# A change to a kernel

A Trainium2 kernel in Tile for eight cores. Each change is traced through the code before it is run; then its result is given, and at the end why.

## The inputs

From the reference program:

~~~python
D_MODEL = 2048
BATCH = 1
SEQ = 256
DEPTH = 2
CHUNK = 64
Q_BLOCK = 128
SB_HEADS = 6
SB_HEAD_DIM = 128
SB_WIDTH = SB_HEADS * SB_HEAD_DIM
SSM_WIDTH = D_MODEL // 4
SSM_GROUP = 16
SSM_GROUPS = SSM_WIDTH // SSM_GROUP
SSM_STATE = 64
DSA_HEADS = 6
DSA_HEAD_DIM = 128
DSA_WIDTH = DSA_HEADS * DSA_HEAD_DIM
IDX_HEADS = 16
IDX_DIM = 64
DSA_MAX_TOPK = 256
REL_BUCKETS = 32
REL_MAX_DIST = 128
D_MIX = SB_WIDTH + SSM_WIDTH + DSA_WIDTH
D_FF = 5504
CONV_WIDTH = 3
N_MOD = 6
LN_EPS = 1e-5
DEEPNORM_ALPHA = (2 * DEPTH) ** 0.25
DEEPNORM_BETA = (8 * DEPTH) ** -0.25
IN_SIZES = (SB_WIDTH, SB_WIDTH, SB_WIDTH, SSM_WIDTH, DSA_WIDTH, DSA_WIDTH, DSA_WIDTH,
            IDX_HEADS * IDX_DIM, IDX_DIM, IDX_HEADS)
IN_COLS = sum(IN_SIZES)
IN_SPLIT_POINTS = tuple(int(s) for s in np.cumsum(IN_SIZES)[:-1])
kernel_name = "hybrid_sb_s5_dsa_deepnorm_adaln_trunk"
~~~

The reference program's inputs, by name, type and shape, before any split over the cores:

~~~text
x: bfloat16 [1, 256, 2048]
c: bfloat16 [1, 2048]
w_ada: bfloat16 [2, 2048, 12288]
b_ada: bfloat16 [2, 12288]
w_in: bfloat16 [2, 2048, 6224]
w_out: bfloat16 [2, 2048, 2048]
ssm_a_re: bfloat16 [2, 32, 64]
ssm_a_im: bfloat16 [2, 32, 64]
ssm_log_dt: bfloat16 [2, 32]
ssm_b_re: bfloat16 [2, 32, 64, 16]
ssm_b_im: bfloat16 [2, 32, 64, 16]
ssm_c_re: bfloat16 [2, 32, 16, 64]
ssm_c_im: bfloat16 [2, 32, 16, 64]
ssm_d: bfloat16 [2, 32, 16]
w_glu: bfloat16 [2, 512, 512]
b_glu: bfloat16 [2, 512]
rel_bias: bfloat16 [32, 6]
ln1_g: bfloat16 [2, 2048]
ln1_b: bfloat16 [2, 2048]
w_up: bfloat16 [2, 2048, 11008]
conv_w: bfloat16 [2, 3, 11008]
conv_b: bfloat16 [2, 11008]
w_down: bfloat16 [2, 5504, 2048]
ln2_g: bfloat16 [2, 2048]
ln2_b: bfloat16 [2, 2048]
~~~

## The kernel

This version passes the check below. Parts that the changes do not touch are left out, as marked.

~~~python
import math
from itertools import islice
import ml_dtypes
import numpy as np
import concourse.bass as bass
from concourse import mybir
BF = mybir.dt.bfloat16
F32 = mybir.dt.float32
AF = mybir.ActivationFunctionType
OP = mybir.AluOpType
AX = mybir.AxisListType
SYNC = mybir.DependencyInfo(mybir.DependencyClass.Sync, mybir.DependencyReason.DATA)
P = 128
T = 256
D = 2048
KT = 16
NFF = 688
NEG = -1e30
ALPHA = 4.0 ** 0.25
SC = 128 ** -0.5
EPS = 1e-5
MAGIC = 12582912.0
CORE = ("core_a", "core_b", "hbm")
GROUPS = [list(range(8))]
Q_OFF = dict(sbq=0, sbk=768, sbv=1536, ssm=2304, dq=2816, dk=3584, dv=4352, iq=5120, ik=6144, iw=6208)
# ... lines 26 to 39 left out
def _bucket(rel):
    n = abs(rel)
    b = n if n < 8 else 8 + sum(n >= x for x in (12, 16, 23, 32, 46, 64, 91))
    return b + (16 if rel > 0 else 0)
def _consts():
# ... lines 45 to 56 left out
    tau = np.tile(np.arange(T, dtype=np.float32)[None], (P, 1))
# ... lines 58 to 80 left out
def kernel(tc, ins, outs):
# ... lines 82 to 89 left out
    def within(v, hi):
        return nc.s_assert_within(v, 0, hi, skip_runtime_bounds_check_because="the core index is in range(8)")
    head = within(pid - (pid >= 6) - (pid >= 7) * (pid - 6), 5)
    isx = pid >= 6
    bias_scr = nc.dram_tensor("bias_scr", [P, 511], BF)
    def coll(out, in_, stream, **pat):
        with tc.collective(replica_groups=GROUPS, shared_outs=[out], sems=1, stream=stream) as cc:
            inc = cc.remote_dma_broadcast_einops(out, in_, remote_sem=cc.sems[0], **pat)
            cc.wait_inc(cc.sems[0], inc, acquire=[out])
    with (
        tc.sbuf_pool(name="cst", bufs=1) as cst,
        tc.sbuf_pool(name="wts", bufs=1) as wp,
        tc.sbuf_pool(name="work", bufs=1) as wk,
        tc.psum_pool(name="ps", bufs=1) as psp,
        nc.allow_non_contiguous_dma(reason="small parameter loads"),
    ):
        def psum(shape=(P, 512), dtype=F32, tag="mm", name="psmm"):
            return psp.tile(list(shape), dtype, tag=tag, bufs=4 if tag == "mm" else 2, name=name)
        def ptr(shape, dtype=BF):
            return psp.tile(list(shape), dtype, tag="tr", bufs=2, name="pstr")
        def tt(o, a, b, op, eng=dve):
            eng.tensor_tensor(o, a, b, op)
        c16 = cst.tile([16, 128], BF, name="c16")
        sp.dma_start(out=c16[:], in_=ins["c"][0].rearrange("(k p) -> k p", p=128))
        rbc = cst.tile([32, 1], BF, name="rbc")
        pool.dma_start(out=rbc[:], in_=ins["rel_bias"][:, bass.ds(head, 1)])
        pc = cst.tile([P, 513], F32, name="pc")
        own = cst.tile([P, P], BF, name="own")
        cb = cst.tile([P, 1280], BF, name="cb")
        act.dma_start(out=cb[:], in_=cb_d[:, :])
        barow = cst.tile([12, 256], BF, name="barow")
        act.dma_start(out=barow[:], in_=ins["b_ada"][:, :].rearrange("l (m f) -> (l m) f", m=6)[:, bass.ds(pid * 256, 256)])
        ident, negu, negones = cb[:, 0:128], cb[:, 128:256], cb[:, 256:384]
        sbneg, onehot = cb[:, 384:768], cb[0:32, 768:1279]
        NB = 12
        chain = []
        def wdma(out, in_):
            i = sp.dma_start(out=out, in_=in_)
            if len(chain) >= 4:
                tc.add_manual_dep(i.ins, chain[-4].ins.name, SYNC, reason="bounded weight prefetch")
            chain.append(i)
        def cols(dst, src, off, n):
            parts = 4 if n >= 256 else 2
            kk = KT // parts
            for h in range(parts):
                wdma(dst[:, h * kk:(h + 1) * kk, :], src[h * kk * P:(h + 1) * kk * P, bass.ds(off, n)].rearrange("(k p) f -> p k f", p=P))
        def ld_ada(t, l, m):
            cols(t[:, :, 0:256], ins["w_ada"][l], pid * 256 + m * D, 256)
        def ld_win0(t, l):
            cols(t[:, :, 0:64], ins["w_in"][l], pid * 64 + Q_OFF["ssm"], 64)
            cols(t[:, :, 64:128], ins["w_in"][l], Q_OFF["ik"], 64)
        def ld_winq(t, l, half):
            for j, nm in enumerate((("dq", "dk"), ("sbq", "sbk"))[half]):
                base = Q_OFF[nm]
                off = pid * 128 + base + isx * (Q_OFF["iq"] + 128 * (2 * half + j) - base - 768) + (pid >= 7) * 384
                cols(t[:, :, 128 * j:128 * j + 128], ins["w_in"][l], within(off, 6208 - 128), 128)
        def ld_winv(t, l):
            cols(t[:, :, 0:128], ins["w_in"][l], head * 128 + Q_OFF["sbv"], 128)
            cols(t[:, :, 128:256], ins["w_in"][l], head * 128 + Q_OFF["dv"], 128)
            cols(t[:, :, 256:272], ins["w_in"][l], Q_OFF["iw"], 16)
        def ld_wout(t, l, i):
            f = t[:].rearrange("p k f -> p (k f)")
            if i == 0:
                wdma(out=f[:, 0:D], in_=ins["w_out"][l, bass.ds(head * 128, 128), :])
                wdma(out=f[:, D:2 * D], in_=ins["w_out"][l, bass.ds(head * 128 + 1280, 128), :])
            else:
                wdma(out=f[0:64, 0:D], in_=ins["w_out"][l, bass.ds(pid * 64 + 768, 64), :])
        def ld_wup(t, l, i):
            src = ins["w_up"][l]
            if i < 4:
                cols(t[:, :, 0:256], src, pid * NFF + (i // 2) * 256 + (i % 2) * 5504, 256)
            elif i == 4:
                cols(t[:, :, 0:128], src, pid * NFF + 512, 128)
                cols(t[:, :, 128:256], src, pid * NFF + 512 + 5504, 128)
            else:
                cols(t[:, :, 0:48], src, pid * NFF + 640, 48)
                cols(t[:, :, 48:112], src, pid * NFF + 6128, 64)
        def ld_wdn(t, l, i):
            f = t[:].rearrange("p k f -> p (k f)")
            src = ins["w_down"][l]
            for j in range(2):
                k = 2 * i + j
                n = P if k < 5 else 48
                wdma(out=f[0:n, j * D:(j + 1) * D], in_=src[k * P:k * P + n, :])
        dskb = cst.tile([64, 4], BF, name="dskb")
        wglu = cst.tile([64, 2, 8, 64], BF, name="wglu")
        flag, adm = pc[:, 0:1], pc[0:16, 1:513].rearrange("p (m t) -> p m t", m=2)
        lnrow = cst.tile([P, P], BF, name="lnrow")
        xob = cst.tile([P, 2, T], BF, name="xob")
        cwT = [None, None]
        allrows = [{}, {}]
        def ld_mix():
            sp.dma_start(out=own[:], in_=own_d[bass.ds(pid, 1), :, :].rearrange("o p f -> (o p) f"))
            sp.dma_start(out=pc[:], in_=pc_d[bass.ds(pid, 1), :, :].rearrange("o p f -> (o p) f"))
            sp.dma_start(out=dskb[:, 0:2], in_=ins["ssm_d"].rearrange("l g h -> (g h) l"))
            sp.dma_start(out=dskb[:, 2:4], in_=ins["b_glu"].rearrange("l f -> f l"))
            for l in range(2):
                sp.dma_start(out=wglu[:, l], in_=ins["w_glu"][l].rearrange("(r p) f -> p r f", p=64))
        def ld_ln(l):
            if l == 0:
                for t, nm in enumerate(("ln1_g", "ln1_b", "ln2_g", "ln2_b")):
                    sp.dma_start(out=lnrow[t * 32:(t + 1) * 32, :], in_=ins[nm][:, :].rearrange("l (k p) -> (l k) p", p=P))
                xv = ins["x"][0].rearrange("(m t) (q f) -> q m t f", m=2, q=8)
                for m in range(2):
                    sp.dma_start(out=xob[:, m, :], in_=xv[:, m, bass.ds(pid * 16, 16), :])
            for nm in ("ln1_g", "ln1_b", "ln2_g", "ln2_b"):
                t = cst.tile([P, T], BF, name=f"{nm}_{l}r")
                sp.dma_start(out=t[:], in_=bass.AP(ins[nm], l * D, [[T, 8], [0, 16], [1, T]]))
                allrows[l][nm] = t
        def ld_conv(l):
            cw = wk.tile([4, 11 * P], BF, tag=f"recv{l}", name=f"cw{l}")
            pool.memset(cw[:, 1328:1408], 0.0)
            for dst, off, n in ((0, 0, 640), (640, 5504, 640), (1280, 640, 48), (1344, 6144, 48)):
                sp.dma_start(out=cw[0:3, dst:dst + n], in_=ins["conv_w"][l][:, bass.ds(pid * NFF + off, n)])
                sp.dma_start(out=cw[3:4, dst:dst + n], in_=ins["conv_b"][l:l + 1, bass.ds(pid * NFF + off, n)])
            cwT[l] = cw
        hooks = {("win", 0, 3): (ld_mix,), ("wout", 0, 1): (lambda: ld_ln(0), lambda: ld_conv(0), lambda: ld_conv(1)), ("wup", 0, 5): (lambda: ld_ln(1),)}
        stream = []
        for l in range(2):
            if l == 0:
                stream += [(("ada", 0, m), ld_ada, (0, m)) for m in (0, 1)]
            stream += [(("win", l, 0), ld_win0, (l,)), (("win", l, 1), ld_winq, (l, 0)), (("win", l, 2), ld_winq, (l, 1)), (("win", l, 3), ld_winv, (l,))]
            stream += [(("ada", l, m), ld_ada, (l, m)) for m in (2, 3, 4, 5)]
            stream += [(("wout", l, i), ld_wout, (l, i)) for i in range(2)]
            if l == 0:
                stream += [(("ada", 1, m), ld_ada, (1, m)) for m in (0, 1)]
            stream += [(("wup", l, i), ld_wup, (l, i)) for i in range(6)]
            stream += [(("wdn", l, i), ld_wdn, (l, i)) for i in range(3)]
        W = {}
        pos = dict(next=0, done=0)
        def fill(limit=99):
            while pos["next"] < min(len(stream), pos["done"] + NB, limit):
                key, fn, args = stream[pos["next"]]
                W[key] = wp.tile([P, KT, 272], BF, tag="w", bufs=NB, name="w_" + "_".join(map(str, key)))
                fn(W[key], *args)
                for h in hooks.get(key, ()):
                    h()
                pos["next"] += 1
        def done(*key):
            assert stream[pos["done"]][0] == key, (stream[pos["done"]][0], key)
            pos["done"] += 1
            fill()
        fill(2)
        xin = [wk.tile([P, D], BF, tag=f"recv{m}", name=f"xin{m}") for m in range(2)]
        for m in range(2):
            wdma(xin[m][:], ins["x"][0, m * P:(m + 1) * P, :])
        fill()
        cf = cst.tile([P, 572], F32, name="cf")
        act.dma_start(out=cf[:], in_=cf_d[:, :])
        identf, bo, tau, sel16 = cf[:, 0:128], cf[:, 128:256], cf[:, 256:512], cf[:, 512:528]
        hmask, bmb, bmc = cf[:, 528:560].rearrange("p (r h) -> p r h", r=2), cf[:, 560:568], cf[0:64, 568:572]
        a_re = cst.tile([P, 4], BF, name="a_re")
        a_im = cst.tile([P, 4], BF, name="a_im")
        ldt = cst.tile([P, 4], BF, name="ldt")
        pool.dma_start(out=a_re[:], in_=ins["ssm_a_re"].rearrange("l (i g) p -> (g p) (l i)", i=2))
        pool.dma_start(out=a_im[:], in_=ins["ssm_a_im"].rearrange("l (i g) p -> (g p) (l i)", i=2))
        for g in range(2):
            src = ins["ssm_log_dt"]
            pool.dma_start(
                out=ldt[64 * g:64 * g + 64, :],
                in_=src[:, :].rearrange("l (i g) -> g (l i)", g=2)[g:g + 1, :].to_broadcast([64, 4]),
            )
        b_re = cst.tile([P, 4, 16], BF, name="b_re")
        b_im = cst.tile([P, 4, 16], BF, name="b_im")
        pool.dma_start(out=b_re[:], in_=ins["ssm_b_re"].rearrange("l (i g) p h -> (g p) (l i) h", i=2))
        pool.dma_start(out=b_im[:], in_=ins["ssm_b_im"].rearrange("l (i g) p h -> (g p) (l i) h", i=2))
        c_re = cst.tile([64, 2, 64], BF, name="c_re")
        c_im = cst.tile([64, 2, 64], BF, name="c_im")
        pool.dma_start(out=c_re[:], in_=ins["ssm_c_re"].rearrange("l g h p -> (g h) l p"))
        pool.dma_start(out=c_im[:], in_=ins["ssm_c_im"].rearrange("l g h p -> (g h) l p"))
        eps_t = cst.tile([P, 1], F32, name="eps_t")
        dve.memset(eps_t[:], EPS)
        mhalf = cst.tile([P, 1], F32, name="mhalf")
# ... lines 263 to 265 left out
        cond = cst.tile([P, KT], BF, name="cond")
        csg = cst.tile([P, KT], F32, name="csg")
# ... lines 268 to 273 left out
        ba = cst.tile([P, 2, 12], F32, name="ba")
        dve.tensor_copy(ba[:], bap[:])
        modn = {l: cst.tile([P, 6, KT], F32, name=f"modn{l}") for l in range(2)}
        def ada(l, ms, stream):
            n = len(ms)
            ps = ptr([P, n * 2], F32)
            for i, m in enumerate(ms):
                w = W["ada", l, m]
                for j in range(2):
                    for k in range(KT):
                        pe.matmul(ps[:, 2 * i + j:2 * i + j + 1], lhsT=w[:, k, j * P:(j + 1) * P], rhs=cond[:, k:k + 1],
                                  start=(k == 0), stop=(k == KT - 1))
                done("ada", l, m)
            loc = cst.tile([P, n, 2], F32, name=f"mloc{l}{ms[0]}")
            dve.tensor_tensor(
                loc[:], ps[:].rearrange("p (m j) -> p m j", j=2),
                ba[:, :, l * 6 + ms[0]:l * 6 + ms[0] + n].rearrange("p j m -> p m j"), OP.add)
            allm = cst.tile([P, 8, n * 2], F32, name=f"mall{l}{ms[0]}")
            coll(allm[:], loc[:].rearrange("p m j -> p (m j)"), stream, repeat="R p f -> S p R f")
            for i, m in enumerate(ms):
                dve.tensor_scalar(
                    modn[l][:, m, :].rearrange("p (r j) -> p r j", j=2), allm[:, :, 2 * i:2 * i + 2],
                    0.0 if m in (0, 3) else 1.0, None, OP.add)
        ada(0, [0, 1], "ada")
        u0 = [wk.tile([P, KT, P], BF, tag=f"ug{m}", name=f"u0{m}") for m in range(2)]
        xT = [wk.tile([P, KT, P], BF, tag=f"part{m}", name=f"xT{m}") for m in range(2)]
# ... lines 300 to 314 left out
        def ct(name, shape=(P, 4)):
            return cst.tile(list(shape), F32, name=name)
# ... lines 317 to 323 left out
        cosT = cst.tile([P, 4, T], BF, name="cosT")
        sinT = cst.tile([P, 4, T], BF, name="sinT")
        ab_re, ab_im = ct("s_abre"), ct("s_abim")
        TWO_PI = 6.2831845
        for li in range(4):
            ph = wk.tile([P, T], F32, tag=f"r{li % 2}", name="ph")
            dve.tensor_scalar(ph[:], tau, th[:, li:li + 1], None, OP.mult)
            for dst, one, shift in ((sinT, ab_im, 0.0), (cosT, ab_re, 0.25)):
                src = ph
                if shift:
                    src = wk.tile([P, T], F32, tag=f"sq{li % 2}", name="ph2")
                    dve.tensor_scalar(src[:], ph[:], shift, None, OP.add)
                rn = wk.tile([P, T], F32, tag=f"rl{li % 2}", name="rn")
# ... lines 337 to 356 left out
        bb = [cst.tile([P, 4, 16], F32, name=f"bb{r}") for r in range(2)]
        t16 = cst.tile([P, 4, 16], F32, name="t16")
# ... lines 359 to 366 left out
        bbT = cst.tile([64, 2, 2, 2, P], BF, name="bbT")
        cT = cst.tile([P, 2, 2, 3, 64], BF, name="cT")
        def ssm_setup(l):
            pb = ptr([64, 4, P])
            for r in range(2):
                bm = wk.tile([P, 2, 4, 16], BF, tag="bm", bufs=2, name="bm")
                for i in range(2):
                    tt(bm[:, i], bb[r][:, 2 * l + i, :].unsqueeze(1).to_broadcast([P, 4, 16]),
                       bmb[:, 4 * i:4 * i + 4].unsqueeze(2).to_broadcast([P, 4, 16]), OP.mult)
                    pe.transpose(pb[:, 2 * r + i, :], bm[:, i].rearrange("p g h -> p (g h)"), ident)
            dve.tensor_copy(bbT[:, l].rearrange("p r i f -> p (r i) f"), pb[:])
            pcx = ptr([P, 4, 64])
            for r, csrc in enumerate((c_re, c_im)):
                cm = wk.tile([64, 4, 64], BF, tag="cm", bufs=2, name="cm")
                tt(cm[:], csrc[:, l, :].unsqueeze(1).to_broadcast([64, 4, 64]),
                   bmc.unsqueeze(2).to_broadcast([64, 4, 64]), OP.mult)
                for i in range(2):
                    pe.transpose(pcx[:, 2 * r + i, :], cm[:, 2 * i:2 * i + 2, :].rearrange("p h f -> p (h f)"), ident[0:64, 0:64])
            dve.tensor_copy(cT[:, l, :, 0, :], pcx[:, 0:2, :])
            dve.tensor_scalar(cT[:, l, :, 1, :], pcx[:, 0:2, :], -1.0, None, OP.mult)
            dve.tensor_scalar(cT[:, l, :, 2, :], pcx[:, 2:4, :], -1.0, None, OP.mult)
        dsk = cst.tile([64, 4], F32, name="dsk")
# ... lines 389 to 391 left out
        for l in range(2):
            mt = cst.tile([P, 2, P], F32, name=f"magt{l}")
# ... lines 394 to 397 left out
        rbias = cst.tile([P, 2, T], BF, name="rbias")
        def bias_setup():
            rb32 = cst.tile([32, P], BF, name="rb32")
            dve.tensor_copy(rb32[:], rbc[:].to_broadcast([32, P]))
            bvp = psum()
            pe.matmul(bvp[:, 0:511], lhsT=rb32[:], rhs=onehot, start=True, stop=True)
            bv = wk.tile([P, 512], BF, tag="r0", name="bv")[:, 0:511]
            dve.tensor_copy(bv[:], bvp[:, 0:511])
            pool.dma_start(out=bias_scr[:, :], in_=bv[:])
            for qb in range(2):
                pool.dma_start(out=rbias[:, qb, :], in_=bass.AP(bias_scr, 255 - 128 * qb, [[510, P], [1, T]]))
        def conv_setup(l):
            pt = ptr([P, 11, 4])
            for i in range(11):
                pe.transpose(pt[:, i, :], cwT[l][:, i * P:(i + 1) * P], ident[0:4, 0:4])
            ctile = cst.tile([P, 11, 4], F32, name=f"cwT{l}")
            dve.tensor_copy(ctile[:], pt[:])
            dve.tensor_scalar(ctile[:, 5:10], ctile[:, 5:10], 0.5, None, OP.mult)
            dve.tensor_scalar(ctile[64:112, 10], ctile[64:112, 10], 0.5, None, OP.mult)
            cwT[l] = ctile
        lnT = cst.tile([P, 4, 2, KT], F32, name="lnT")
        def ln_setup():
            lnp = ptr([P, P])
            pe.transpose(lnp[:], lnrow[:], ident)
            dve.tensor_copy(lnT[:].rearrange("p t l k -> p (t l k)"), lnp[:])
        class U0:
            def __init__(self, t):
                self.t = t
            def natural(self, m):
                pass
            def rhs(self, k):
                return self.t[:, k, :]
            lhs = rhs
        class UG:
            def __init__(self, t):
                self.t = t
            def rhs(self, k):
                return self.t[:, :, (k % 2) * 8 + k // 2, :]
            def natural(self, m):
                self.n = wk.tile([P, KT, 8, 16], BF, tag=f"part{m}", name="unat")
                dve.tensor_copy(self.n[:].rearrange("p k r a -> p r k a"), self.t[:])
            def lhs(self, k):
                return self.n[:, (k % 2) * 8 + k // 2].rearrange("p r a -> p (r a)")
        def gate_rows(l, mod, name):
            g = wk.tile([P, 2, 8, 16], F32, tag="gexp", name="gexp")
            dve.tensor_copy(g[:], modn[l][:, mod, :].rearrange("p (q j) -> p j q", j=2).unsqueeze(3).to_broadcast([P, 2, 8, 16]))
            ps = psum([P, T])
            for j in range(2):
                pe.matmul(ps[:, j * P:(j + 1) * P], lhsT=g[:, j].rearrange("p q t -> p (q t)"), rhs=identf,
                          start=(j == 0), stop=(j == 1), skip_group_check=True)
            t = wk.tile([P, T], F32, tag=name, name=name)
            act.copy(t[:], ps[:])
            return t
        def mod_scale(l, sc_m, sh_m, gsl, bsl, name):
            s = wk.tile([P, KT], F32, tag="ms", bufs=2, name=f"s{name}")
            t = wk.tile([P, KT], F32, tag="mt", bufs=2, name=f"t{name}")
            sv = s[:].rearrange("p (j q) -> p j q", j=2)
            tv = t[:].rearrange("p (j q) -> p j q", j=2)
            nat = lambda ap: ap.rearrange("p (q j) -> p j q", j=2)
            sc, sh = nat(modn[l][:, sc_m, :]), nat(modn[l][:, sh_m, :])
            dve.tensor_tensor(sv, nat(gsl), sc, OP.mult)
            dve.tensor_tensor(tv, nat(bsl), sc, OP.mult)
            dve.tensor_tensor(tv, tv, sh, OP.add)
            return s, t
        mm = lambda o, a, b, st, sp_: pe.matmul(o, lhsT=a, rhs=b, start=st, stop=sp_, skip_group_check=True)
        W2 = lambda key, l, i, c0, n: W[key, l, i // 2][:].rearrange("p k f -> p (k f)")[:, (i % 2) * D + c0:(i % 2) * D + c0 + n]
        def proj(m, lhs_list, w, box):
            part = wk.tile([P, 8, T], BF, tag=f"part{m}", name=f"part{m}")
            n = len(lhs_list)
            pss = [psum() for _ in range(4)]
            for i, (lf, kk) in enumerate(lhs_list):
                if i < n - 2:
                    for q in range(4):
                        pe.matmul(pss[q][:], lhsT=lf, rhs=w(i, q * 512, 512)[0:kk, :], start=(i == 0), stop=False)
                    yield
            for q in range(4):
                for i in (n - 2, n - 1):
                    lf, kk = lhs_list[i]
                    pe.matmul(pss[q][:], lhsT=lf, rhs=w(i, q * 512, 512)[0:kk, :], start=(i == 0), stop=(i == n - 1))
                dst = part[:, 2 * q:2 * q + 2, :].rearrange("p b f -> p (b f)")
                if q % 2:
                    act.copy(dst, pss[q][:])
                else:
                    dve.tensor_copy(dst, pss[q][:])
            yield
            recv = wk.tile([P, 8, T], BF, tag=f"recv{m}", name=f"recv{m}")
            coll(recv[:], part[:], f"rs{m}", rearrange="R (S a) b c -> S (b a) R c")
            box["recv"] = recv
            yield
        def norm(m, box, gate, xa_m, s_t, t_t, grow, brow, last):
            recv = box["recv"]
            r = wk.tile([P, T], F32, tag=f"r{m}", name="r")
            st = wk.tile([P, 2], F32, tag="st", bufs=2, name="st")
            ps = psum([P, T])
            for R in range(8):
                pe.matmul(ps[:], lhsT=ident, rhs=recv[:, R, :], start=(R == 0), stop=(R == 7))
            dve.tensor_tensor(r[:], ps[:], gate[:], OP.mult)
            dve.scalar_tensor_tensor(r[:], xa_m, ALPHA, r[:], OP.mult, OP.add, accum_out=st[:, 0:1])
            sq = wk.tile([P, T], F32, tag=f"sq{m}", name="sq")
            act.activation(sq[:], r[:], AF.Square, accum_out=st[:, 1:2])
            yield
            pst = ptr([P, 2], F32)
            pe.matmul(pst[:], lhsT=bo, rhs=st[:], start=True, stop=True)
            sm = wk.tile([P, 4], F32, tag="sm", bufs=2, name="sm")
            dve.tensor_copy(sm[:, 0:2], pst[:])
            dve.scalar_tensor_tensor(sm[:, 2:3], sm[:, 0:1], sm[:, 0:1], sm[:, 1:2], OP.mult, OP.subtract)
            dve.tensor_scalar(sm[:, 3:4], sm[:, 2:3], -1.0, EPS, OP.mult, OP.add)
            pool.tensor_tensor(sm[:, 3:4], sm[:, 3:4], mhalf[:], OP.pow)
            if not last:
                nb = wk.tile([P, T], BF, tag=f"nb{m}", name="nb")
                dve.tensor_scalar(nb[:], r[:], sm[:, 0:1], sm[:, 3:4], OP.subtract, OP.mult)
                yield
                tp = ptr([P, 2, P])
                for j in range(2):
                    pe.transpose(tp[:, j, :], nb[:, j * P:(j + 1) * P], ident)
                um = wk.tile([P, KT, 16], F32, tag=f"sq{m}", name="um")
                tt(um[:], tp[:].rearrange("p j (q t) -> p (j q) t", q=8), s_t[:].unsqueeze(2).to_broadcast([P, KT, 16]), OP.mult)
                ub = wk.tile([P, KT, 16], BF, tag=f"ub{m}", name="ub")
                tt(ub[:], um[:], t_t[:].unsqueeze(2).to_broadcast([P, KT, 16]), OP.add)
                ug = wk.tile([P, 8, KT, 16], BF, tag=f"ug{m}", name="ug")
                coll(ug[:].rearrange("p r k t -> p r (k t)"), ub[:].rearrange("p k t -> p (k t)"), f"ag{m}", repeat="R p f -> S p R f")
                box["u"] = UG(ug)
                yield
                nx = wk.tile([P, T], F32, tag=f"xa{m}", bufs=2, name="xa")
                dve.tensor_scalar(nx[:], r[:], sm[:, 0:1], sm[:, 3:4], OP.subtract, OP.mult)
                tt(nx[:], nx[:], grow[:], OP.mult)
                tt(nx[:], nx[:], brow[:], OP.add)
                box["x"] = nx[:]
                yield
                return
            nf = wk.tile([P, T], F32, tag=f"sq{m}", name="nf")
            dve.tensor_scalar(nf[:], r[:], sm[:, 0:1], sm[:, 3:4], OP.subtract, OP.mult)
            tt(nf[:], nf[:], grow[:], OP.mult)
            yo = wk.tile([P, T], BF, tag=f"nb{m}", name="yo")
            tt(yo[:], nf[:], brow[:], OP.add)
            fin = wk.tile([P, 8, T], BF, tag=f"ug{m}", name="fin")
            coll(fin[:], yo[:], f"ag{m}", repeat="R p f -> S p R f")
            ov = outs[0][0].rearrange("(m r a) (q f) -> m q a r f", m=2, r=8, q=8)
            for q in range(8):
                (sp, act)[q % 2].dma_start(out=ov[m, q], in_=fin[q * 16:q * 16 + 16])
        xa = [xob[:, m, :] for m in range(2)]
        hf = lambda m: slice(m * P, (m + 1) * P)
        def step(g, n=1):
            for _ in range(n):
                next(g, None)
        def fin(*gs):
            gs = list(gs)
            while gs:
                for g in list(gs):
                    try:
                        next(g)
                    except StopIteration:
                        gs.remove(g)
        order = tc.manual_schedule(engines={mybir.EngineType.PE})
        order.__enter__()
        U = [U0(u0[0]), U0(u0[1])]
        prev = None
        for l in range(2):
            rows = allrows[l]
            us = wk.tile([64, T], BF, name="us")
            kx = wk.tile([P, T], BF, name="kx")
            tb = wk.tile([P, 4, T], BF, name="tb")
            vn = wk.tile([P, 2, 256], BF, name="vn")
            iw = wk.tile([P, 2, 16], BF, name="iw")
            sbo = wk.tile([P, T], BF, name="sbo")
            dso = wk.tile([P, T], BF, name="dso")
            so = wk.tile([64, T], BF, name="so")
            carry = []
            st8 = [dict(), dict()]
            def qblocks(m):
                pb = psum([P, 4, P])
                for b in range(4):
                    for k in range(KT):
                        pe.matmul(pb[:, b, :], lhsT=W["win", l, 1 + b // 2][:, k, P * (b % 2):P * (b % 2) + P], rhs=U[m].rhs(k),
                                  start=(k == 0), stop=(k == KT - 1))
                    if b < 3:
                        yield
                qs = wk.tile([P, 8, 4, 16], BF, tag="qs", bufs=2, name="qs")
                dve.tensor_copy(qs[:, :, 0:2], pb[:, 0:2].rearrange("p b (s a) -> p s b a", a=16))
                act.copy(qs[:, :, 2:4], pb[:, 2:4].rearrange("p b (s a) -> p s b a", a=16))
                qr = wk.tile([P, 8, 64], BF, tag="qr", bufs=2, name="qr")
# ... lines 579 to 583 left out
            def keys(m):
                p5 = psum([P, P])
                for k in range(KT):
                    pe.matmul(p5[:], lhsT=W["win", l, 0][:, k, 0:128], rhs=U[m].rhs(k), start=(k == 0), stop=(k == KT - 1))
                act.copy(us[:, hf(m)], p5[0:64, :])
                act.copy(kx[64:128, hf(m)], p5[64:128, :])
                dve.tensor_copy(kx[0:64, hf(m)], p5[64:128, :])
                yield
            def values(m):
                U[m].natural(m)
                pv = psum([P, 272])
                for k in range(KT):
                    pe.matmul(pv[:], lhsT=U[m].lhs(k), rhs=W["win", l, 3][:, k, :], start=(k == 0), stop=(k == KT - 1))
                act.copy(iw[:, m, :], pv[:, 256:272])
                act.copy(vn[:, m, :], pv[:, 0:256])
                yield
            def scores(m):
                n = P * (m + 1)
                pw = ptr([P, 16], F32)
                pe.matmul(pw[:], lhsT=own[:], rhs=iw[:, m, :], start=True, stop=True)
                wm = wk.tile([P, 2, 16], F32, tag="wm", bufs=2, name="wm")
                tt(wm[:], hmask, pw[:].unsqueeze(1).to_broadcast([P, 2, 16]), OP.mult)
                wsel = wk.tile([P, 2], F32, tag="wsel", bufs=2, name="wsel")
                dve.reduce_sum(wsel[:], wm[:], AX.X)
                selw = wk.tile([P, 2, 16], F32, tag="selw", bufs=2, name="selw")
# ... lines 609 to 611 left out
                for par in range(2):
                    ks = slice(64 * par, 64 * par + 64)
                    psx = psum([P, n])
                    for R in range(2):
                        pe.matmul(psx[64 * R:64 * R + 64, :], lhsT=qr[ks, 6 + R, :], rhs=kx[ks, 0:n], start=True, stop=True, skip_group_check=True)
                    t = wk.tile([P, n], F32, tag=f"rl{par}", name="rl")
                    if par:
# ... lines 619 to 622 left out
                yield
                sc_ps = psum([16, n], name="scps")
                for par in range(2):
                    pe.matmul(sc_ps[:], lhsT=selw[:, par, :], rhs=rl[par][:], start=(par == 0), stop=(par == 1))
                work = wk.tile([16, n], F32, tag="work", name="work")
                tt(work[:], sc_ps[:], adm[:, m, 0:n], OP.add)
                yield
                for _ in range(8):
                    m8 = wk.tile([16, 8], F32, tag="m8", bufs=2, name="m8")
# ... lines 632 to 634 left out
                nm = wk.tile([16, n], BF, tag="nm", name="nm")
                dve.tensor_scalar(nm[:], work[:], -2.5e38, NEG, OP.is_gt, OP.mult)
                nmask = wk.tile([P, n], BF, tag=f"nmask{m}", name="nmask")
# ... lines 638 to 640 left out
            def ssm(m):
                pbu = psum([P, 2, 2, P])
                for r in range(2):
                    for i in range(2):
                        mm(pbu[:, r, i, :], bbT[:, l, r, i, :], us[:, hf(m)], r + i == 0, r + i == 2)
                bu = wk.tile([P, 2, 2, P], BF, tag="bu", name="bu")
                act.copy(bu[:], pbu[:])
                yield
                cs, sn = cosT[:, 2 * l:2 * l + 2, hf(m)], sinT[:, 2 * l:2 * l + 2, hf(m)]
                st_ = lambda nm: wk.tile([P, 2, P], BF, tag=nm, name=nm)
                x1, x2, x3, x4 = st_("sx1"), st_("sx2"), st_("sx3"), st_("sx4")
                tt(x1[:], bu[:, 0], cs, OP.mult)
                tt(x2[:], bu[:, 1], sn, OP.mult)
                tt(x1[:], x1[:], x2[:], OP.add)
                tt(x3[:], bu[:, 1], cs, OP.mult)
                tt(x4[:], bu[:, 0], sn, OP.mult)
                tt(x3[:], x3[:], x4[:], OP.subtract)
                g = [wk.tile([P, 2, P], BF, tag=f"sg{r}", bufs=2, name="sg") for r in range(2)]
                for r, x in enumerate((x1, x3)):
                    if m:
                        c = wk.tile([P, 2], F32, tag="sc", bufs=2, name="sc")
                        tt(c[:], carry[r][:, :, P - 1], mag[:, 2 * l:2 * l + 2], OP.mult)
                        tt(x[:, :, 0], x[:, :, 0], c[:], OP.add)
                    dve.tensor_tensor_scan(g[r][:].rearrange("p i t -> p (i t)"), magt[l][:].rearrange("p i t -> p (i t)"),
                                           x[:].rearrange("p i t -> p (i t)"), 0.0, OP.mult, OP.add)
                    yield
                carry[:] = g
                h1, h2, h3, h4 = st_("sx2"), st_("sx4"), st_("sx1"), st_("sx3")
                tt(h1[:], g[0][:], cs, OP.mult)
                tt(h2[:], g[1][:], sn, OP.mult)
                tt(h3[:], g[0][:], sn, OP.mult)
                tt(h4[:], g[1][:], cs, OP.mult)
                yield
                yp = psum([64, P], name="yp")
                for i in range(2):
                    for t, v in ((h1, 0), (h2, 1), (h3, 2), (h4, 2)):
                        pe.matmul(yp[:], lhsT=cT[:, l, i, v, :], rhs=t[:, i, :], start=(i == 0 and t is h1), stop=(i == 1 and t is h4))
                ys = wk.tile([64, P], F32, tag="ys", name="ys")
                dve.scalar_tensor_tensor(ys[:], us[:, hf(m)], dsk[:, l:l + 1], yp[:], OP.mult, OP.add)
                y2 = wk.tile([64, P], F32, tag="y2", name="y2")
                act.activation(y2[:], ys[:], AF.Square)
                yield
                dve.tensor_scalar(y2[:], y2[:], 0.044715, 1.0, OP.mult, OP.add)
                tt(y2[:], y2[:], ys[:], OP.mult)
                act.activation(y2[:], y2[:], AF.Tanh, scale=0.7978845608028654)
                yield
                dve.tensor_scalar(y2[:], y2[:], 0.5, 0.5, OP.mult, OP.add)
                yg = wk.tile([64, P], BF, tag="yg", bufs=2, name="yg")
                tt(yg[:], y2[:], ys[:], OP.mult)
                yall = wk.tile([64, 8, P], BF, tag="yall", bufs=2, name="yall")
                coll(yall[:], yg[:], f"ssm{m}", repeat="R p f -> S p R f")
                yield
                gp = psum([64, P], name="gp")
                for R in range(8):
                    pe.matmul(gp[:], lhsT=wglu[:, l, R, :], rhs=yall[:, R, :], start=(R == 0), stop=(R == 7))
                sg = wk.tile([64, P], F32, tag="y2", name="sgl")
                act.activation(sg[:], gp[:], AF.Tanh, scale=0.5, bias=dsk[:, 2 + l:3 + l])
                dve.tensor_scalar(sg[:], sg[:], 0.5, 0.5, OP.mult, OP.add)
                tt(so[:, hf(m)], sg[:], yg[:], OP.mult)
                yield
            def stick(m):
                n = P * (m + 1)
                sbq, sbk = tb[:, 2, hf(m)], tb[:, 3, :]
                z = psum([P, n], tag="at")
                for kb in range(m + 1):
                    mm(z[:, hf(kb)], sbk[:, hf(kb)], sbq, kb == 0, False)
                mm(z[:], ident, sbneg[:, 0:128] if m == 0 else sbneg[:, 128:384], False, True)
                az = wk.tile([P, n], F32, tag="az", name="az")
                act.activation(az[:], z[:], AF.Abs)
                act.activation(az[:], az[:], AF.Exp, scale=-1.0)
                act.activation(az[:], az[:], AF.Ln, bias=1.0)
                spl = wk.tile([P, n], BF, tag="spl", name="spl")
                dve.scalar_tensor_tensor(spl[:], z[:], 0.0, az[:], OP.max, OP.add)
                yield
                mm(z[:], negu, spl[:], False, m == 0)
                if m:
                    mm(z[:, 0:128], negones, spl[:, 128:256], False, True)
                wt = wk.tile([P, n], BF, tag="wt", name="wt")
                act.activation(wt[:], z[:], AF.Exp)
                yield
                osb = psum([P, P])
                for kb in range(m + 1):
                    mm(osb[:], vn[:, kb, 0:128], wt[:, hf(kb)], kb == 0, kb == m)
                act.activation(sbo[:, hf(m)], osb[:], AF.Identity, scale=flag)
                yield
            def sparse(m):
                n = P * (m + 1)
                dq, dk = tb[:, 0, hf(m)], tb[:, 1, 0:n]
                lg = psum([P, n], tag="at")
                mm(lg[:], dq, dk, True, False)
                mm(lg[:], ident, rbias[:, m, 0:n], False, False)
                mm(lg[:], ident, st8[m]["nmask"][:], False, True)
                sx = wk.tile([P, 4], F32, tag="sx", bufs=2, name="sx")
                dve.reduce_max(sx[:, 0:1], lg[:], AX.X, negate=True)
                pn = wk.tile([P, n], BF, tag="pn", name="pn")
                act.activation(pn[:], lg[:], AF.Exp, bias=sx[:, 0:1], accum_out=sx[:, 1:2])
                dve.reciprocal(sx[:, 2:3], sx[:, 1:2])
                dve.tensor_scalar(pn[:], pn[:], sx[:, 2:3], flag, OP.mult, OP.mult)
                yield
                pT = ptr([P, n])
                for kb in range(m + 1):
                    pe.transpose(pT[:, hf(kb)], pn[:, hf(kb)], ident)
                pts = wk.tile([P, n], BF, tag="pts", name="pts")
                dve.tensor_copy(pts[:], pT[:])
                yield
                od = psum([P, P])
                for kb in range(m + 1):
                    mm(od[:], vn[:, kb, 128:256], pts[:, hf(kb)], kb == 0, kb == m)
                act.copy(dso[:, hf(m)], od[:])
                yield
            def outp(m, box):
                lst = [(sbo[:, hf(m)], P), (so[:, hf(m)], 64), (dso[:, hf(m)], P)]
                return proj(m, lst, lambda i, c0, n: W2("wout", l, (0, 2, 1)[i], c0, n), box)
            hT = wk.tile([P, 6, T], BF, tag="hT", name="hT")
            tails = wk.tile([P, 11, 2], F32, tag="tails", name="tails")
            dve.memset(tails[:], 0.0)
            def up(m, UF):
                def conv(key, col, i, np_):
                    ps = psum([P, P + 2])
                    for k in range(KT):
                        pe.matmul(ps[0:np_, 2:P + 2], lhsT=W["wup", l, key][:, k, col:col + np_], rhs=UF.rhs(k), start=(k == 0), stop=(k == KT - 1))
                    dve.tensor_copy(ps[0:np_, 0:2], tails[0:np_, i, :])
                    dst = wk.tile([P, P], F32, tag="cv", bufs=4, name="cv")
                    w = lambda j: cwT[l][0:np_, i, j:j + 1]
                    act.activation(dst[0:np_, :], ps[0:np_, 2:P + 2], AF.Identity, scale=w(2), bias=w(3))
                    dve.scalar_tensor_tensor(dst[0:np_, :], ps[0:np_, 1:P + 1], w(1), dst[0:np_, :], OP.mult, OP.add)
                    dve.scalar_tensor_tensor(dst[0:np_, :], ps[0:np_, 0:P], w(0), dst[0:np_, :], OP.mult, OP.add)
                    if m == 0:
                        act.copy(tails[0:np_, i, :], ps[0:np_, P:P + 2])
                    return dst
                for i in (5, 0, 1, 2, 3, 4):
                    np_ = P if i < 5 else 48
                    if i < 4:
                        cg = conv(2 * (i // 2), P * (i % 2), i, P)
                        cv = conv(2 * (i // 2) + 1, P * (i % 2), 5 + i, P)
                    elif i == 4:
                        cg, cv = conv(4, 0, 4, P), conv(4, P, 9, P)
                    else:
                        cg = conv(5, 0, 10, 112)
                        cv = wk.tile([P, P], F32, tag="cv", bufs=4, name="cvl")
                        dve.tensor_copy(cv[0:48, :], cg[64:112, :])
                    sg = wk.tile([P, P], F32, tag="sgf", bufs=2, name="sgf")
                    act.activation(sg[0:np_, :], cg[0:np_, :], AF.Tanh, scale=0.5)
                    dve.scalar_tensor_tensor(sg[0:np_, :], sg[0:np_, :], 1.0, cg[0:np_, :], OP.add, OP.mult)
                    tt(hT[0:np_, i, hf(m)], sg[0:np_, :], cv[0:np_, :], OP.mult)
                    yield
            def down(m, box):
                ks = (5, 0, 1, 2, 3, 4)
                lst = [(hT[0:(P if i < 5 else 48), i, hf(m)], P if i < 5 else 48) for i in ks]
                return proj(m, lst, lambda i, c0, n: W2("wdn", l, ks[i], c0, n), box)
            q = [qblocks(m) for m in range(2)]
            ix = [scores(m) for m in range(2)]
            sm_ = [ssm(m) for m in range(2)]
            sb = [stick(m) for m in range(2)]
            ds = [sparse(m) for m in range(2)]
            if l == 0:
                for b in range(2):
                    for m in range(2):
                        step(q[m], 2)
                ssm_setup(0)
                fin(keys(0))
                fin(keys(1))
                step(sm_[0], 4)
                bias_setup()
                fin(values(0))
                step(ix[0])
                fin(values(1))
                step(ix[0])
                step(sb[0])
                step(sm_[1], 1)
                fin(ix[0], islice(sm_[0], 3))
                step(ix[1], 2)
                step(sb[0], 2)
                step(sm_[1], 4)
                ln_setup()
                conv_setup(0)
                conv_setup(1)
                ssm_setup(1)
            else:
                step(q[0], 2)
                step(prev)
                step(q[0])
                step(prev)
                step(q[0])
                fin(keys(0))
                fin(prev)
                U[1] = box2[1]["u"]
                xa[1] = box2[1]["x"]
                fin(values(0))
                step(sm_[0], 4)
                step(sb[0])
                step(ix[0], 4)
                fin(q[1])
                fin(islice(ix[0], 2), islice(sm_[0], 3))
                fin(keys(1))
                fin(ix[0])
                step(sm_[1], 4)
                fin(values(1))
                step(sb[0], 2)
                step(sm_[0])
                step(ix[1], 2)
            for i in range(4):
                done("win", l, i)
            if l == 1:
                ada(l, [2, 3, 4, 5], "ada")
            fin(islice(ix[1], 2), islice(sm_[1], 3))
            step(sb[1])
            fin(islice(ix[1], 1), sm_[0])
            fin(islice(ix[1], 3), ds[0])
            box1 = [dict(act=True), {}]
            box2 = [{}, {}]
            fin(outp(0, box1[0]))
            step(sb[1], 2)
            fin(ix[1])
            if l == 0:
                ada(l, [2, 3, 4, 5], "ada")
            gate_m = gate_rows(l, 2, "gate_m")
            gate_f = gate_rows(l, 5, "gate_f")
            s1, t1 = mod_scale(l, 4, 3, lnT[:, 0, l, :], lnT[:, 1, l, :], "f")
            ln1 = [norm(m, box1[m], gate_m, xa[m], s1, t1, rows["ln1_g"], rows["ln1_b"], False) for m in range(2)]
            fin(ln1[0])
            fin(sm_[1])
            fin(ds[1])
            fin(outp(1, box1[1]))
            done("wout", l, 0)
            done("wout", l, 1)
            u0_ = up(0, box1[0]["u"])
            step(u0_, 2)
            step(ln1[1])
            step(u0_, 1)
            step(ln1[1])
            step(u0_, 1)
            fin(ln1[1])
            fin(u0_)
            xa = [box1[0]["x"], box1[1]["x"]]
            fin(down(0, box2[0]))
            if l == 0:
                ada(1, [0, 1], "ada")
                s2, t2 = mod_scale(1, 1, 0, lnT[:, 2, 0, :], lnT[:, 3, 0, :], "m")
            else:
                s2 = t2 = None
            ln2 = [norm(m, box2[m], gate_f, xa[m], s2, t2, rows["ln2_g"], rows["ln2_b"], l == 1) for m in range(2)]
            u1_ = up(1, box1[1]["u"])
            step(u1_, 2)
            step(ln2[0])
            step(u1_, 1)
            step(ln2[0])
            step(u1_, 1)
            fin(ln2[0])
            fin(u1_)
            for i in range(6):
                done("wup", l, i)
            fin(down(1, box2[1]))
            for i in range(3):
                done("wdn", l, i)
            if l == 0:
                U = [box2[0]["u"], None]
                xa = [box2[0]["x"], None]
                prev = ln2[1]
            else:
                fin(ln2[1])
        order.__exit__(None, None, None)
~~~

## The check

Each version is built for the chip and then run in the instruction-level simulator with its race detector on. The run must end, and the outputs must be finite and agree with the reference within bounds. A version can fail by a data race, a semaphore race, a deadlock, NaN or inf, wrong values, a read of memory that it has not written, or a refusal by the build. The simulator fills memory that was never written with NaN and refuses most reads of bytes that still belong to an earlier tile. Tile gives a tile its slot at its first write; tiles of one tag take their slots in the order in which the code first writes them, while other ready work may be reordered; a deadlock over slots is found when the kernel is built. The race detector takes semaphore waits and drains, with what follows from them, as order. Queue order serves between TensorE's matmuls and transposes, except in the row-tile case below; on another engine it does not order a compute instruction's write after an earlier compute instruction's read, whatever the distance. It also counts as data races, when nothing orders them, two engines on one PSUM bank and 32-partition quadrant, reads included; two matmuls from different row tiles of one tiling mode into one bank and quadrant; and two Pool instructions in which different Q7 cores both read or both write the same 16 partitions, the cores being counted from each operand's start partition. A wait on an engine's compute instruction covers its earlier compute instructions. Most reads of SBUF or PSUM bytes last written under another tensor's name are refused, padding included.

## Change 1, to the kernel above

~~~diff
--- before.py
+++ after.py
@@ -208,7 +208,7 @@
         for l in range(2):
             if l == 0:
                 stream += [(("ada", 0, m), ld_ada, (0, m)) for m in (0, 1)]
-            stream += [(("win", l, 0), ld_win0, (l,)), (("win", l, 1), ld_winq, (l, 0)), (("win", l, 2), ld_winq, (l, 1)), (("win", l, 3), ld_winv, (l,))]
+            stream += [(("win", l, 1), ld_winq, (l, 0)), (("win", l, 2), ld_winq, (l, 1)), (("win", l, 0), ld_win0, (l,)), (("win", l, 3), ld_winv, (l,))]
             stream += [(("ada", l, m), ld_ada, (l, m)) for m in (2, 3, 4, 5)]
             stream += [(("wout", l, i), ld_wout, (l, i)) for i in range(2)]
             if l == 0:
@@ -793,29 +793,49 @@
             sm_ = [ssm(m) for m in range(2)]
             sb = [stick(m) for m in range(2)]
             ds = [sparse(m) for m in range(2)]
+            box1 = [{}, {}]
+            nbox2 = [{}, {}]
             if l == 0:
-                for b in range(2):
-                    for m in range(2):
-                        step(q[m], 2)
+                fin(q[0])
                 ssm_setup(0)
                 fin(keys(0))
+                step(sm_[0])
+                fin(q[1])
                 fin(keys(1))
-                step(sm_[0], 4)
-                bias_setup()
+                step(sm_[0], 3)
                 fin(values(0))
                 step(ix[0])
+                bias_setup()
+                step(sb[0])
+                step(ix[0])
                 fin(values(1))
-                step(ix[0])
-                step(sb[0])
-                step(sm_[1], 1)
-                fin(ix[0], islice(sm_[0], 3))
+                step(sm_[1])
+                step(ix[0], 9)
+                step(sm_[0], 2)
+                step(sb[0], 2)
                 step(ix[1], 2)
-                step(sb[0], 2)
-                step(sm_[1], 4)
+                step(sm_[0])
+                step(sm_[1], 3)
+                for i in (1, 2, 0, 3):
+                    done("win", l, i)
+                ada(l, [2, 3, 4, 5], "ada")
+                step(sm_[1])
+                ssm_setup(1)
+                step(ds[0])
+                step(ix[1], 9)
+                step(sm_[1], 2)
+                step(ds[0])
+                fin(sm_[0])
+                fin(ds[0])
+                fin(outp(0, box1[0]))
+                step(sb[1], 3)
+                fin(sm_[1])
                 ln_setup()
                 conv_setup(0)
                 conv_setup(1)
-                ssm_setup(1)
+                gate_m = gate_rows(l, 2, "gate_m")
+                gate_f = gate_rows(l, 5, "gate_f")
+                s1, t1 = mod_scale(l, 4, 3, lnT[:, 0, l, :], lnT[:, 1, l, :], "f")
             else:
                 step(q[0], 2)
                 step(prev)
@@ -826,42 +846,42 @@
                 fin(prev)
                 U[1] = box2[1]["u"]
                 xa[1] = box2[1]["x"]
+                step(sm_[0])
                 fin(values(0))
-                step(sm_[0], 4)
+                step(sm_[0], 3)
                 step(sb[0])
-                step(ix[0], 4)
+                step(ix[0], 11)
                 fin(q[1])
-                fin(islice(ix[0], 2), islice(sm_[0], 3))
+                step(sm_[0], 3)
+                step(sb[0], 2)
                 fin(keys(1))
-                fin(ix[0])
-                step(sm_[1], 4)
+                step(sm_[1])
                 fin(values(1))
-                step(sb[0], 2)
-                step(sm_[0])
-                step(ix[1], 2)
-            for i in range(4):
-                done("win", l, i)
-            if l == 1:
+                step(ds[0])
+                step(ix[1])
+                fin(sm_[0])
+                step(ix[1])
+                step(sm_[1], 3)
+                step(ds[0])
+                step(ix[1], 9)
+                for i in (1, 2, 0, 3):
+                    done("win", l, i)
                 ada(l, [2, 3, 4, 5], "ada")
-            fin(islice(ix[1], 2), islice(sm_[1], 3))
-            step(sb[1])
-            fin(islice(ix[1], 1), sm_[0])
-            fin(islice(ix[1], 3), ds[0])
-            box1 = [dict(act=True), {}]
-            box2 = [{}, {}]
-            fin(outp(0, box1[0]))
-            step(sb[1], 2)
-            fin(ix[1])
-            if l == 0:
-                ada(l, [2, 3, 4, 5], "ada")
-            gate_m = gate_rows(l, 2, "gate_m")
-            gate_f = gate_rows(l, 5, "gate_f")
-            s1, t1 = mod_scale(l, 4, 3, lnT[:, 0, l, :], lnT[:, 1, l, :], "f")
+                step(sm_[1], 3)
+                fin(ds[0])
+                fin(outp(0, box1[0]))
+                step(sb[1], 3)
+                gate_m = gate_rows(l, 2, "gate_m")
+                fin(sm_[1])
+                gate_f = gate_rows(l, 5, "gate_f")
+                s1, t1 = mod_scale(l, 4, 3, lnT[:, 0, l, :], lnT[:, 1, l, :], "f")
             ln1 = [norm(m, box1[m], gate_m, xa[m], s1, t1, rows["ln1_g"], rows["ln1_b"], False) for m in range(2)]
+            fin(ds[1])
+            o1 = outp(1, box1[1])
+            step(o1)
+            step(ln1[0])
+            fin(o1)
             fin(ln1[0])
-            fin(sm_[1])
-            fin(ds[1])
-            fin(outp(1, box1[1]))
             done("wout", l, 0)
             done("wout", l, 1)
             u0_ = up(0, box1[0]["u"])
@@ -873,13 +893,13 @@
             fin(ln1[1])
             fin(u0_)
             xa = [box1[0]["x"], box1[1]["x"]]
-            fin(down(0, box2[0]))
+            fin(down(0, nbox2[0]))
             if l == 0:
                 ada(1, [0, 1], "ada")
                 s2, t2 = mod_scale(1, 1, 0, lnT[:, 2, 0, :], lnT[:, 3, 0, :], "m")
             else:
                 s2 = t2 = None
-            ln2 = [norm(m, box2[m], gate_f, xa[m], s2, t2, rows["ln2_g"], rows["ln2_b"], l == 1) for m in range(2)]
+            ln2 = [norm(m, nbox2[m], gate_f, xa[m], s2, t2, rows["ln2_g"], rows["ln2_b"], l == 1) for m in range(2)]
             u1_ = up(1, box1[1]["u"])
             step(u1_, 2)
             step(ln2[0])
@@ -890,10 +910,11 @@
             fin(u1_)
             for i in range(6):
                 done("wup", l, i)
-            fin(down(1, box2[1]))
+            fin(down(1, nbox2[1]))
             for i in range(3):
                 done("wdn", l, i)
             if l == 0:
+                box2 = nbox2
                 U = [box2[0]["u"], None]
                 xa = [box2[0]["x"], None]
                 prev = ln2[1]
~~~

### Trace

1. Hunks in order.
 - `stream`: each layer's `win` loads now go 1, 2, 0, 3 (tag "w", 12 slots).
 - Layer 0: the step sequence of `q`, `sm_`, `ix`, `sb`, `ds` is rewritten. `ada(0,[2..5])` and `outp(0)` move earlier. `ln_setup`, `conv_setup` and the gate rows now follow `outp(0)`. This touches PSUM tags mm, at, tr and SBUF tags recv0, sx*, y2.
 - Layer 1: a similar reordering, with `gate_rows` split around `fin(sm_[1])`.
 - Common tail: `fin(ds[1])`, `o1 = outp(1, box1[1])`, `step(o1)`, `step(ln1[0])`, `fin(o1)`, `fin(ln1[0])`. This touches tags mm, part1, recv1, recv0.
 - `box2` is split into `nbox2`, bound to `box2` at the end of layer 0.

2. Weight order. `done` asserts that the stream key matches. Layer 0 calls `ada(0,[0,1])`, then `for i in (1, 2, 0, 3): done("win", l, i)`, then `ada(l,[2,3,4,5])`, then wout 0, 1. The stream lists win 1, 2, 0, 3, ada 2 to 5, wout 0, 1: it matches. Layer 1 has the same sequence. In both layers `values(1)`, `keys(1)` and both q generators precede the `done("win", ...)` calls, so no win tile is read after its `done`. The hook on ("win",0,3) still fires in the first 12 fills (indices 0 to 11, with win 3 at index 5).

3. `box2`. In layer 1 `U[1] = box2[1]["u"]` reads the name bound by `box2 = nbox2` at the end of layer 0. `prev` is `ln2[1]`, whose closure holds that same `nbox2[1]` dict. A fresh `nbox2` in layer 1 does not disturb it. The dropped `act=True` key is read by no printed line.

4. Step counts. `ssm` yields 8 times: bu, two scans, h, y2 square, tanh, coll, end. In layer 0 `sm_[0]` takes 1+3+2+1 = 7, then `fin`; `sm_[1]` takes 1+3+1+2 = 7, then `fin`. `carry` is set on the fourth advance of `sm_[0]`, and `sm_[1]` reads it on its second and third, later. The ordering holds. `y2` (one slot): `sm_[0]` has issued its `yg` product at step 7 before `sm_[1]` writes `y2` at step 5, and the `sgl` of `sm_[0]` is written after step 7 of `sm_[1]`. The last reads therefore come first in code.

5. `ix[0]` takes 1+1+9 = 11 advances before `ds[0]`, which reads `st8[m]["nmask"]`. The printed yields are two, plus whatever the loop of 8 holds. Those lines of `scores` are partly left out; with one yield per trip, the tenth yield ends the loop and the eleventh advance runs the nmask code. `stick` has 3 yields, and 1+2 advances for `sb[0]` and 3 for `sb[1]` issue all its work; `values(0)` and `values(1)` come before the `vn` reads. `bias_setup` precedes `ds[0]`.

6. Is recv0 a slot cycle? `cw0` has tag recv0, and its last reads are the transposes of `conv_setup(0)`. `fin(outp(0, box1[0]))` now writes the next recv0 tile, through `coll(recv[:], ...)`, earlier in code than those transposes. The collective must wait for the release of `cw0`. The TensorE work before the transposes is `outp(0)`'s matmuls, `sb[1]`, the end of `sm_[1]` and `ln_setup`. None reads recv0, and the ssm1 collective was issued at step 7 of `sm_[1]`, before `outp(0)`. The first TensorE reader of recv0 is `ln1[0]`, after `conv_setup`. The transposes can run, so no cycle arises from TensorE order here.

7. `lnT` is written by `ln_setup` before the layer 0 `mod_scale`, and `modn[0]` for 2 to 5 is set by the earlier `ada`. `ssm_setup(1)` and `conv_setup(1)` run in layer 0 before their layer 1 uses. No unwritten read appears here.

8. PSUM capacity. `psum` gives tag mm `bufs=4`, and tags at and tr take 2 each. At one 2 KiB bank per tile that is 8 banks. The Trainium skill's PSUM page gives 8 banks per partition, so mm has exactly four slots and no spare.

9. The tail by hand. `outp` builds `lst` with 3 entries, so `n = 3` in `proj`. On `step(o1)`, i = 0 satisfies `i < n - 2` (0 < 1). For q = 0..3, `pe.matmul(pss[q][:], ..., start=(i == 0), stop=False)` writes four mm tiles for the first time, then `yield`. All four mm slots are now held by `pss[0..3]`. Their readers, `act.copy(dst, pss[q][:])` and `dve.tensor_copy(dst, pss[q][:])`, come only after the loop over `i in (n - 2, n - 1)`, past that yield.

10. Next is `step(ln1[0])`. The first part of `norm` does `ps = psum([P, T])`, default tag "mm", then `for R in range(8): pe.matmul(ps[:], lhsT=ident, rhs=recv[:, R, :], ...)`. That first write needs a fifth mm slot. Only then does `fin(o1)` issue the i = 1 and i = 2 matmuls into `pss[q]`, followed by the copies.

11. Could the scheduler put the remaining `o1` matmuls first? `order = tc.manual_schedule(engines={mybir.EngineType.PE})` is entered before the layer loop and left after it, so TensorE keeps code order. The norm matmul waits for one of `pss[0..3]` to be released. That release needs the copy of `pss[q]`, the copy needs the final matmuls into `pss[q]`, and those stand behind the norm matmul on TensorE. The cycle is closed.

12. Could one of the four slots be free otherwise? `ps` is not under "tr" or "at": the call passes only a shape. Each `pss[q]` is written at i = 0 and again at i = 1 and 2 of the same tile, so it cannot be released between. The block before ran `fin(ln1[0])` whole and only later `fin(outp(1, box1[1]))`, so five mm tiles were never open together. Here they are, on every schedule, first in layer 0.

13. Other places, briefly. `qblocks` holds one mm tile across yields, and layer 1's `step(prev)` between q steps adds one at a time. `up` with `step(ln1[1])` or `step(ln2[0])` has no open accumulation at its yields. `fin(outp(0, ...))` and `fin(down(...))` run `proj` whole. Only the new `o1` split exceeds four.

14. Weighing. The tracing assertions hold, and no race or stale read comes earlier in the printed lines. The slot cycle between `pss[0..3]` and the `ps` of `ln1[0]` is certain on any schedule and would be met when the slots are assigned at build. The forecast is a deadlock.

Verdict before the run: it deadlocks (chance of passing: 3 in 100).

### Result

The version deadlocked.

~~~text
concourse.bass_interp.DeadlockException: Deadlock detected!
Tile tails_2351 (needed by I-2352, InstMemset from kernel.py::756) is waiting for a slot of tag 'tails' (without tag= or offset=, a tile's tag is its name) of pool 'work' (bufs=1); all of that tag's slots are held by tails_558.
Tile recv0_1860 (needed by I-1861, InstRemoteDMABroadcastHostgenTriggerAnt from kernel.py::96) is waiting for a slot of tag 'recv0' (without tag= or offset=, a tile's tag is its name) of pool 'work' (bufs=1); all of that tag's slots are held by recv0_1321.
Tile psmm_1442 (needed by I-1443, InstMatmult from kernel.py::493) is waiting for a slot of tag 'mm' of pool 'ps' (bufs=4); all of that tag's slots are held by psmm_1432, psmm_1433, psmm_1434, psmm_1435.
Tile w_wdn_0_2_1499 (needed by I-1500, InstDMACopy from kernel.py::127) is waiting for a slot of tag 'w' of pool 'wts' (bufs=12); all of that tag's slots are held by w_ada_1_0_296, w_ada_1_1_333, w_wdn_0_0_1140, w_wdn_0_1_1175, w_wout_0_0_189, w_wout_0_1_192, w_wup_0_0_1005, w_wup_0_1_1010, w_wup_0_2_1015, w_wup_0_3_1020, w_wup_0_4_1058, w_wup_0_5_1095.
If the tiles on a line above must be live at the same time, raise bufs= for their tag or give some of them another tag.
Core 0, ins I-1444, InstMatmult from kernel.py::493 deadlocked waiting for instruction I-1443, InstMatmult from kernel.py::493 to start in instruction I-1444
Core 0, ins I-1445, InstMatmult from kernel.py::493 deadlocked waiting for instruction I-1444, InstMatmult from kernel.py::493 to start in instruction I-1445
Core 0, ins I-1451, InstTensorTensor from kernel.py::494 deadlocked waiting for instruction I-1450, InstMatmult from kernel.py::493 to complete in instruction I-1451
Core 0, ins I-1452, InstTensorScalarPtr from kernel.py::495 deadlocked waiting for instruction I-1451, InstTensorTensor from kernel.py::494 to complete in instruction I-1452
Core 0, ins I-1454, InstActivation from kernel.py::497 deadlocked waiting for instruction I-1452, InstTe
~~~

## Trying a fix

Steps 9 to 11 found this fault: psmm_1442, first written by I-1443, is the `ps` of `ln1[0]`; psmm_1432 to psmm_1435 are `pss[0..3]`. A repair needs a slot outside "mm". Tag "at" keeps the overlap, since `stick` and `sparse` have issued their last reads by then.

~~~diff
--- before.py
+++ after.py
@@ -489,5 +489,5 @@
             r = wk.tile([P, T], F32, tag=f"r{m}", name="r")
             st = wk.tile([P, 2], F32, tag="st", bufs=2, name="st")
-            ps = psum([P, T])
+            ps = psum([P, T], tag="at")
             for R in range(8):
                 pe.matmul(ps[:], lhsT=ident, rhs=recv[:, R, :], start=(R == 0), stop=(R == 7))
~~~

The sum of `norm` takes one of two "at" slots, whose earlier holders `z` and `lg` have their readers issued at every `norm` start, so TensorE can go on to the second part of `o1`. PSUM stays at 4 + 2 + 2 banks. In layer 1 `prev` uses the tag before `sb[0]`, with nothing open. The risk is a second fault in the rewritten step sequence of layer 1, including its left-out lines, which this build never reached. Chance of passing: 85 in 100.

The patched version passed the check.

The run confirms that the patch cures the fault for the check: the overlap of `o1` and `ln1[0]` stays, nothing of the change is given up, and no other printed place needs it. It was not run on a chip. "A repair needs a slot outside "mm"" is too strong: `fin(o1)` before `step(ln1[0])` also breaks the cycle, but loses the overlap. "which this build never reached" is false of the tracing: `tails_2351` belongs to layer 1.

## Why change 1 failed

The rule is the check's own: a tile takes its slot at its first write, and a deadlock over slots is found when the kernel is built. A tile keeps its slot until its last use. So where every slot of a tag is held by a tile that still has uses to come, a first write of that tag that stands ahead of those uses on an engine held to code order can never be granted a slot.

Before the change, `fin(ln1[0])` ended before `fin(outp(1, box1[1]))` began, so the sum of `norm` and the four tiles of `proj` never needed slots together.

On a chip. The build stops while the instructions are being ordered, so no program exists and nothing reaches a chip.

The trace in hindsight. The forecast was right, and steps 9 to 11 decided it.

Step 12 is right that in the old order five mm tiles were never open together, but its "Here they are" is false: five are needed at once, yet the fifth never gets a slot.

Step 5 rested on left-out lines of `scores` for its count of eleven advances; the patched version passes with those counts. The result confirms step 6 so far as it goes: the `recv0` line names `recv0_1321` as holder, not `cw0`, so a later tile did obtain the slot after `cw0`.

To carry over. When a generator is split at a yield that leaves tiles with uses still to come, add to them the most tiles of that tag that the code run in between must hold at once, and compare the sum with the tag's `bufs`, with TensorE held to code order.
